# A change to a kernel

A Trainium2 kernel in raw Bass. Each change is traced through the code before it is run; then its result is given, and at the end why.

## The inputs

From the reference program:

~~~python
D_MODEL = 1024
BATCH = 1
SEQ = 256
DEPTH = 2
N_HEADS = 8
N_KV_HEADS = 2
HEAD_DIM = 64
ATTN_WIDTH = N_HEADS * HEAD_DIM
KV_WIDTH = N_KV_HEADS * HEAD_DIM
WINDOW = 128
ROT_DIM = HEAD_DIM // 4
ROPE_THETA = 500000.0
HGRN_HEADS = 4
HGRN_HEAD_DIM = 128
HGRN_WIDTH = HGRN_HEADS * HGRN_HEAD_DIM
CHUNK = 64
NORM_EPS = 1e-6
MASK_VALUE = -1e30
SPLITS = (ATTN_WIDTH, KV_WIDTH, KV_WIDTH, ATTN_WIDTH,
          HGRN_WIDTH, HGRN_WIDTH, HGRN_WIDTH, HGRN_WIDTH,
          D_MODEL, D_MODEL)
IN_WIDTH = 2 * ATTN_WIDTH + 2 * KV_WIDTH + 4 * HGRN_WIDTH + 2 * D_MODEL
DEPTH_2 = 1
N_ATT_HEADS = 8
ATT_WIDTH = N_ATT_HEADS * HEAD_DIM
Q_BLOCK = 128
CONV_WIDTH = 512
CONV_K = 3
N_GROUPS = 4
EXPERTS_PER_GROUP = 4
N_EXPERTS = N_GROUPS * EXPERTS_PER_GROUP
TOP_K_IN_GROUP = 2
D_EXPERT = 256
PLE_DIM = 256
EPS = 1e-6
NEG_INF = -1e30
PROJ_SIZES = (ATT_WIDTH, ATT_WIDTH, ATT_WIDTH, N_ATT_HEADS,
              CONV_WIDTH, CONV_WIDTH, CONV_WIDTH, D_MODEL, D_MODEL)
def setup_inputs(seed=0):
    out = dict(first_inputs(seed))
    for name, value in second_inputs(seed + 1).items():
        if name != "x":
            out[name + "_2"] = value
    return out
def setup_inputs(seed=0):
    import zlib
    import numpy as np
    out = dict(_drawn_inputs(seed))
    spreads = {}
    factors = {'attn_sinks': 8.0,
     'lb_logits': 6.515,
     'q_norm_g_2': 3.968,
     'k_norm_g_2': 4.785,
     'b_rg_2': 3.176,
     'b_re_2': 21.435,
     'ple_norm_g_2': 6.364}
    for name, (base, spread) in spreads.items():
        noise = np.random.default_rng([zlib.crc32(name.encode()), seed]).standard_normal(out[name].shape)
        drawn = base * np.exp(spread * noise) if base else spread * noise
        out[name] = __import__('jax').numpy.asarray(drawn.astype(out[name].dtype))
    for name, factor in factors.items():
        out[name] = (out[name] * factor).astype(out[name].dtype)
    return out
~~~

## The kernel

This version passes the check below. Parts that the changes do not touch are left out, as marked.

~~~python
from contextlib import ExitStack
import numpy as np
import concourse.bass as bass
from concourse import mybir
F32 = mybir.dt.float32
F32R = mybir.dt.float32r
I32 = mybir.dt.int32
U8 = mybir.dt.uint8
U32 = mybir.dt.uint32
ALU = mybir.AluOpType
ACT = mybir.ActivationFunctionType
AX = mybir.AxisListType.X
P = 128
TT = 2
D = 1024
HEAD = 64
KT = D // P
W = 512
# ... lines 19 to 27 left out
B1_TILES = []
# ... lines 29 to 33 left out
NT1 = len(B1_TILES)
# ... lines 35 to 84 left out
        self.first = first
        n = len(names)
        self.per = [(n + (p == first)) // 2 for p in range(2)]
    def turn(self, name, layer=0):
# ... lines 89 to 115 left out
def build(nc, A, out):
    ctx = ExitStack()
    with ctx:
# ... lines 119 to 122 left out
        raw = sb("raw", [P, RING, 2048])
        w_hi = sb("w_hi", [P, RING, 2048], F32R)
        w_lo = sb("w_lo", [P, RING, 2048], F32R)
        x = sb("x", [P, TT, D])
        xm = sb("xm", [P, TT * D])
        hT_hi = sb("hT_hi", [P, KT, TT * P], F32R)
        hT_lo = sb("hT_lo", [P, KT, TT * P], F32R)
# ... lines 130 to 154 left out
        ident = sb("ident", [P, P])
# ... lines 156 to 164 left out
        gain = sb("gain", [P, KT])
# ... lines 166 to 215 left out
        E = [xm[:, 0:1024], xm[:, 1024:2048]]
# ... lines 217 to 248 left out
        los = [w_lo[:, i, :] for i in range(RING)] + [w_lo3[:, :]]
# ... lines 250 to 253 left out
        def part(first, *shape):
# ... lines 255 to 257 left out
            out = small[:, first:first + n]
# ... lines 259 to 269 left out
        by_size, minus_at, before = part(582, 4), part(586, 4), part(594, 4)
# ... lines 271 to 280 left out
        aux = [ctx.enter_context(nc.psum_tensor(f"aux{i}", [P, 1024], F32)) for i in range(2)]
# ... lines 282 to 286 left out
        raw_loaded = [sem(f"raw_loaded{i}") for i in range(RING + 1)]
        hi_split, lo_split, tile_done = sem("hi_split"), sem("lo_split"), sem("tile_done")
# ... lines 289 to 295 left out
        hT_hi_ready, hT_lo_ready = sem("hT_hi_ready"), sem("hT_lo_ready")
        names = ("ident_ready", "iota_ready", "amask_ready", "cols_ready", "setup_pe", "lb_in", "lb_exp",
# ... lines 298 to 301 left out
                 "sinkexp_ready", "pT_ready", "z_ready", "g_ready", "gate_ready", "merged", "osq_ready", "oss_ready",
                 "ostd_ready", "b_ready", "bT_hi_ready", "bT_lo_ready", "a_ready", "aT_hi_ready", "aT_lo_ready",
                 "wf_zero", "wf_hi_ready", "wf_lo_ready", "f_bias_in", "f_abs", "f_exp", "cT_ready", "qsq_ready", "qss_ready",
                 "qstd_ready", "q2_ready", "y_ready", "x1_ready",
                 "pT_lo_ready", "x_part", "wr_ready", "logits_T_ready", "logits_ready", "xT_ready", "x_hi_ready", "x_lo_ready", "router_ready", "shift_ready", "exp_ready",
                 "ffn_gain_in", "iota_done", "consts_ready", "ghot_ready", "rank_ready", "total_ready", "order_ready", "pick_ready", "slot_diag_ready",
# ... lines 308 to 314 stand in the diff
        def tile_width(tile):
            return tile[2] * tile[4]
        rows = [("norm_w", A["norm_w"].rearrange("l (k c) -> (l k) c", c=P)),
                ("lb", A["lb_logits"].rearrange("l (k c) -> (l k) c", c=P)),
                ("hgrn", A["hgrn_norm_w"]),
                ("attn_norm", A["attn_norm_g_2"].rearrange("(k c) -> k c", c=P)),
# ... lines 321 to 328 left out
                dst = colrows[a:a + COL_COUNT[name], :]
                if src.shape[1] < P:
                    dst = dst.rearrange("r (two c) -> r two c", two=2)
                    src = src.unsqueeze(1).broadcast_to([1, 2, HEAD])
                engine.dma_start(dst, src).then_inc(loaded, 16)
# ... lines 334 to 339 stand in the diff
        def _(sp):
            def load(t, halves, sofar):
                sp.wait_ge(lo_split, sofar + 1)
                sp.sem_inc(S["load_begun"], 1)
                (dst, src), second = halves
                if t % NT1 in (0, 1):
                    sp.dma_start(dst, src).then_inc(S["half_loaded%d" % (t % NT1)], 16)
                    sp.sem_inc(raw_loaded[slot(t)], 16)
                else:
                    sp.dma_start(dst, src).then_inc(raw_loaded[slot(t)], 16)
                sp.dma_start(*second).then_inc(raw_loaded[slot(t)], 16)
            def halves(t, tile, layer=None):
                matrix, k0, nk, col, width = tile
                w = A[matrix] if layer is None else A[matrix][layer]
                src = w[k0 * P:(k0 + nk) * P, col:col + width].rearrange("(k p) n -> p k n", p=P)
                dst = raws[slot(t)][:, 0:nk * width].rearrange("p (k n) -> p k n", n=width)
                return [(dst[:, 0:nk // 2], src[:, 0:nk // 2]), (dst[:, nk // 2:nk], src[:, nk // 2:nk])]
            def load_late(t, halves_):
                if slot_before(t) in WHOLE_TILES:
                    sp.wait_ge(tile_done, RING + slot_before(t) + 1)
                elif slot_before(t) is not None:
                    sp.wait_ge(lo_split, RING + nth_split(slot_before(t)) + 1)
                else:
                    sp.wait_ge(S["router_ready"], 1)
                for dst, src in halves_:
                    sp.dma_start(dst, src).then_inc(raw_loaded[slot(t)], 16)
            def expert_halves(t, e, part):
                if part == "down":
                    src = A["w_down_2"][e].rearrange("(p k) n -> p (k n)", k=2)
                    return [(raws[slot(t)][:, i * D:(i + 1) * D], src[:, i * D:(i + 1) * D]) for i in range(2)]
                dst = raws[slot(t)].rearrange("p (m n) -> p m n", m=2)
                c = slice(part * D, (part + 1) * D)
# ... lines 372 to 383 stand in the diff
                sp.dma_start(bias[:, a:a + n], src.partition_broadcast(P)).then_inc(in_small, 16)
            sp.dma_start(wf[:], A["w_in_2"][:, 1536:1544].rearrange("(k p) n -> p k n", p=P)).then_inc(in_small, 16)
            sp.dma_start(wr[:, :, 0:4], A["w_rg_2"].rearrange("(k p) n -> p k n", p=P)).then_inc(in_small, 16)
            sp.dma_start(wr[:, :, 4:20], A["w_re_2"].rearrange("(k p) n -> p k n", p=P)).then_inc(in_small, 16)
            for i in range(NT2):
                load(T2 + i, halves(T2 + i, B2_TILES[i]), T2 + i)
                if i == 0:
                    sp.wait_ge(hT_lo_ready, 4 * KT)
                    sp.dma_start(fw, A["final_norm_w"].partition_broadcast(P)).then_inc(in_fw, 16)
                if i == 1:
                    sp.wait_ge(S["b_ready"], 2)
                    sp.dma_start(p_tok, A["p_2"].rearrange("(t p) n -> p t n", p=P)).then_inc(in_p, 16)
# ... lines 396 to 398 left out
            sp.wait_ge(S["order_ready"], 1)
            first = []
            for key in EXPERT_TILES:
                kind, s = key
                t = AT_TILE[key]
                if kind == "up0" and s < 4:
                    first.append(sp.value_load(order_i[0:1, s:s + 1], min_val=0, max_val=3))
                part = {"up0": 0, "up1": 1, "down": "down"}[kind]
                pieces = expert_halves(t, first[s % 4] * 4 + s // 4, part)
                if t == TM + 1:
                    sp.wait_ge(lo_split, RING + slot_before(t) + 1)
                    for half in range(2):
                        for dst, src in pieces:
                            c = slice(half * W, (half + 1) * W)
                            sp.dma_start(dst[:, c], src[:, c]).then_inc(S["first_loaded%d" % half], 16)
                    sp.sem_inc(raw_loaded[slot(t)], 32)
                else:
                    load_late(t, pieces)
            for i, tile in enumerate(group_tiles("w_pg_2", 0, W, KT) + group_tiles("w_pg_2", W, W, KT)):
                load_late(TG + i, halves(TG + i, tile))
            for i, (tt, a, b) in enumerate(OUT_PIECES):
                sp.wait_ge(S["final_ready"], i + 1)
                sp.dma_start(out[tt * P:(tt + 1) * P, a:b], x[:, tt, a:b]).then_inc(S["out_done"], 16)
            sp.wait_ge(S["out_done"], 16 * len(OUT_PIECES))
        @block.gpsimd
        def _(pool):
            angle_count = [0]
            def step(ins):
                angle_count[0] += 1
                ins.then_inc(S["angle_chain"], 1)
                pool.wait_ge(S["angle_chain"], angle_count[0])
            def rope_angles():
# ... lines 431 to 438 left out
                step(pool.tensor_scalar(rope_t[:, 1], rope_t[:, 1], 12582912.0, None, ALU.subtract))
# ... lines 440 to 451 left out
            pool.memset(ident[:], 0.0).then_inc(S["pool_chain"], 1)
# ... lines 453 to 485 left out
            pool.affine_select(out=sel3, in_=sel3, compare_op=ALU.not_equal, fill=-1.0, base=-64,
                               pattern=[[-1, 8], [0, P]], channel_multiplier=1).then_inc(S["selneg_ready"], 1)
            pool.affine_select(out=tri[:, 0:P], in_=tri[:, 0:P], compare_op=ALU.is_ge, fill=0.0, base=0,
                               pattern=[[1, P]], channel_multiplier=-1).then_inc(S["tri_ready"], 1)
# ... lines 490 to 494 left out
            def late_low(tt):
                return pool.tensor_tensor(of_x(x_lo, tt), x[:, tt, W:2 * W].rearrange("p (q k) -> p q k", k=KT),
                                          of_x(x_hi, tt).bitcast(F32), ALU.subtract).then_inc(S["x_lo_ready"], 1)
# ... lines 498 to 503 left out
            pool.tensor_tensor(hT_quarter[:, :, :], hT_hi[:, :, 192:256].bitcast(F32), hT_lo[:, :, 192:256].bitcast(F32), ALU.add
                               ).then_inc(S["quarter_ready"], 1)
        @block.tensor
        def _(pe):
            pe.sem_inc(tile_done, RING)
            for p in range(2):
                pe.sem_inc(mm_free[p], 1)
                pe.sem_inc(aux_free[p], 1)
# ... lines 512 to 519 left out
            def use_tile(t, sofar, body, n, width=2048, first_half=None):
                if first_half is None:
                    pe.wait_ge(lo_split, sofar + (RING + 1))
# ... lines 523 to 528 left out
            def first_products(dst, w, acts, acts_wait, first_half):
                for k in range(2):
                    if first_half == 1 and k == 0:
                        pe.wait_ge(S["first_quarter"], 1)
                    else:
                        pe.wait_ge(S["half_hi"], first_half)
# ... lines 535 to 540 left out
                pe.wait_ge(S["half_lo"], first_half)
                for k in range(2):
                    for c in range(4):
                        pe.matmul(dst[:, c * 256:(c + 1) * 256], w[1][:, k, c * P:(c + 1) * P], acts[0][:, k, :],
                                  start=False, stop=False, skip_group_check=True)
            def group_T(tiles, first, sofar, acts, turn, acts_wait=None, between=None, mid=None, first_half=None):
                pair, value = turn
                pe.wait_ge(mm_free[pair], value)
# ... lines 549 to 558 stand in the diff
                                pe.wait_ge(lo_split, sofar + (RING + 2))
                            if first_half is not None and j == 0 and k < 2:
                                if k == 0:
                                    first_products(mm[pair], parts, acts, acts_wait, first_half)
                                continue
                            if acts_wait is not None:
# ... lines 565 to 570 left out
                    use_tile(first + j, sofar + j, body, W, first_half=first_half)
                    if between is not None:
                        between(j)
            def group(tiles, first, sofar, lhs, turn, lhs_wait=None, between=None, mid=None, in_aux=False, first_half=None, mid_at=2):
# ... lines 575 to 577 left out
                for j, tile in enumerate(tiles):
# ... lines 579 to 581 left out
                    def body(parts):
                        for k in range(nk):
                            if first_half is not None and k == 0:
                                pe.wait_ge(S["half_lo"], first_half + j)
                            if first_half is not None and k == 2:
                                pe.wait_ge(lo_split, sofar + (RING + 1 + j))
                            if mid is not None and j == 0 and k == mid_at:
                                mid()
                            if lhs_wait is not None:
# ... lines 591 to 596 left out
                    use_tile(first + j, sofar + j, body, n, nk * n, first_half)
                    if between is not None:
# ... lines 599 to 605 left out
            def transposes(turn, blocks):
                ps = begin(turn)
                for i, b in enumerate(blocks):
                    last = pe.transpose(ps[:, i * P:(i + 1) * P], b, ident[:])
                end(turn, last)
            def x_transposes(turn, h, halves):
                if halves is not None:
                    pe.wait_ge(x_ready, halves)
                transposes(turn, [x[:, tt, k * P:(k + 1) * P] for k in range(4 * h, 4 * h + 4) for tt in range(TT)])
            def h_transposes(turn, n, halves, c):
# ... lines 616 to 624 left out
            hT, aT, bT = (hT_hi, hT_lo), (aT_hi, aT_lo), (bT_hi, bT_lo)
# ... lines 626 to 670 left out
            def keep_busy(times):
                for i in range(times):
                    pe.matmul(aux[0][:, W:W + P], ident[:], ident[:], start=True, stop=True)
            pe.wait_ge(S["ident_ready"], 1)
            keep_busy(4)
            pe.wait_ge(in_norm_w, 16)
            pe.transpose(mm[1][:, 0:2 * KT], colrows[0:2 * KT, :], ident[0:2 * KT, 0:2 * KT]).then_inc(S["setup_pe"], 1)
            keep_busy(2)
            pe.wait_ge(in_x[0], 16)
# ... lines 680 to 686 stand in the diff
            keep_busy(2)
            for L in range(2):
                def job(name):
                    return AUX1.turn(name, L)
                def level(j):
# ... lines 692 to 746 left out
                def col_transposes():
                    if L == 0:
                        pe.wait_ge(in_rows, 16 * 9)
                        pe.transpose(mm[1][:, W:W + N_COLS], colrows, ident[0:N_COLS, 0:N_COLS]).then_inc(S["setup_pe"], 1)
# ... lines 751 to 784 left out
                for i, name in enumerate(("o0", "o1")):
# ... lines 786 to 788 left out
                    if i == 0:
                        pe.sem_inc(aux_ready[AUX1.turn("O0")[0]], 1)
# ... lines 791 to 807 left out
            def scores2(u):
                if u == 0:
# ... lines 810 to 812 left out
                    pe.wait_ge(S["selneg_ready"], 1)
# ... lines 814 to 897 left out
            pe.wait_ge(lo_split, TM + RING + 1)
# ... lines 899 to 939 left out
            def up(s, part):
                t = AT_TILE["up%d" % part, s]
                if t in WHOLE_TILES:
                    pe.wait_ge(raw_loaded[slot(t)], 32 * loads_of(t))
                    if s == 3 and part == 0:
                        pe.wait_ge(S["quarter_ready"], 1)
                elif s > 0:
                    pe.wait_ge(lo_split, nth_split(t) + RING + 1)
# ... lines 948 to 961 left out
                for k in range(4):
                    if s == 0:
                        pe.wait_ge(hT_lo_ready, 6 * KT + 4 * part + k + 1)
                        if k < 3:
                            pe.wait_ge(S["quarter_lo"], 3 * part + k + 1)
                        else:
                            pe.wait_ge(lo_split, t + RING + 1)
# ... lines 969 to 985 left out
            def down(s):
                t = AT_TILE["down", s]
                pe.wait_ge(lo_split, nth_split(t) + RING + 1)
# ... lines 989 to 1062 left out
        def _(act):
            act.sem_inc(hi_split, RING)
# ... lines 1065 to 1068 left out
            def link(ins):
                chain[0] += 1
                ins.then_inc(S["act_chain"], 1)
                act.wait_ge(S["act_chain"], chain[0])
            def release(ins, free, value, event):
                ins.then_inc(free, 1)
                act.wait_ge(free, value + 1)
                act.sem_inc(event, 1)
            def hi(t, width, sofar, loads):
                act.wait_ge(raw_loaded[slot(t)], loads)
                act.wait_ge(tile_done, sofar + 1)
                act.activation(w_hi[:, slot(t), 0:width], raw[:, slot(t), 0:width], ACT.Copy).then_inc(hi_split, 1)
            def hi_in_halves(t, sofar, loads, stage):
                act.wait_ge(S["half_loaded%d" % (t % NT1)], stage * 16 + 16)
                act.wait_ge(tile_done, sofar + 1)
                act.activation(w_hi[:, slot(t), 0:1024], raw[:, slot(t), 0:1024], ACT.Copy).then_inc(S["half_hi"], 1)
                act.wait_ge(raw_loaded[slot(t)], loads)
                act.activation(w_hi[:, slot(t), 1024:2048], raw[:, slot(t), 1024:2048], ACT.Copy).then_inc(hi_split, 1)
            def squares(h, halves):
                if halves is not None:
                    act.wait_ge(x_ready, halves)
# ... lines 1090 to 1093 left out
                if h == 0:
                    link(act.activation(st[:, 4:6], st[:, 0:2], ACT.Identity, bias=one[:, 0:1], scale=1.0 / D))
            def root():
                for tt in range(TT):
                    ins = act.activation(st[:, 6 + tt:7 + tt], st[:, 2 + tt:3 + tt], ACT.Sqrt, bias=st[:, 4 + tt:5 + tt],
                                         scale=1.0 / D)
                ins.then_inc(std_ready, 1)
            def split_T(turn, h, gains, use):
                pair, value = turn
                act.wait_ge(aux_ready[pair], value)
                for k in range(4):
                    act.activation(hT_hi[:, 4 * h + k, :], aux[pair][:, k * 256:(k + 1) * 256], ACT.Copy,
                                   scale=gains[:, 4 * h + k:4 * h + k + 1]).then_inc(hT_hi_ready, 1)
            def split_H(turn, c):
                pair, value = turn
                act.wait_ge(aux_ready[pair], value)
                for j in range(2):
                    k = 4 * c + 2 * j
                    act.activation(hT_hi[:, k:k + 2, :].rearrange("p k t -> p (k t)"), aux[pair][:, j * W:(j + 1) * W], ACT.Copy
                                   ).then_inc(hT_hi_ready, 2)
# ... lines 1114 to 1121 left out
            def copy_out(dst, turn, width, event, func=ACT.Copy, **kw):
                pair, value = turn
                act.wait_ge(aux_ready[pair], value)
                ins = act.activation(dst, aux[pair][:, 0:width], func, **kw)
                release(ins, aux_free[pair], value, event)
# ... lines 1127 to 1142 stand in the diff
            squares(0, None)
            hi_in_halves(1, 1, 32, 0)
            split_T(AUX1.turn("N1"), 1, gain, 0)
            for L in range(2):
                def per(i):
                    return L * (32 * NT1 // RING) + 32 * (i // RING + 1)
                def layer_hi(i):
                    if i >= NT1:
                        hi_in_halves(i, L * NT1 + i, per(i), L + 1)
                    else:
                        hi(i, tile_width(B1_TILES[i]) if i < NT1 else 2048, L * NT1 + i, per(i))
# ... lines 1154 to 1161 left out
                def sigmoids():
# ... lines 1163 to 1165 left out
                    act.activation(kTh[:], fT, ACT.Sigmoid, scale=-1.0).then_inc(S["sig_ready"], 1)
                def logarithms():
                    for h in range(4):
                        c = slice(h * 256, (h + 1) * 256)
                        ins = act.activation(logf[:, c], E[0][:, c], ACT.Ln, scale=lcols[:, 4 + h:5 + h],
                                             bias=lcols[:, h:h + 1])
                    ins.then_inc(S["log_ready"], 1)
                def mm_out(name, dst, event, func=ACT.Copy):
                    pair, value = MM1.turn(name, L)
                    act.wait_ge(S["r_ready"], L + 1)
                    act.wait_ge(tile_done, L * NT1 + (LAST1[name] + RING + 1))
                    for tt in range(TT):
                        ins = act.activation(dst[:, tt, :], mm[pair][:, tt * W:(tt + 1) * W], func, scale=r[:, tt:tt + 1])
# ... lines 1179 to 1185 left out
                def quad_exp():
                    act.wait_ge(S["D_ready"], level_count("quad", L))
                    act.activation(fT, logf, ACT.Exp, scale=-1.0)
# ... lines 1189 to 1193 left out
                def kv_out():
                    pair, value = MM1.turn("kv", L)
                    act.wait_ge(S["k_taken"], L + 1)
                    for tt in range(TT):
                        ins = act.activation(v_sb[:, tt, :], mm[pair][:, tt * W + P:tt * W + 2 * P], ACT.Copy,
                                             scale=r[:, tt:tt + 1])
                    release(ins, mm_free[pair], value, S["v_ready"])
                def q_out():
                    pair, value = MM1.turn("q", L)
                    act.wait_ge(tile_done, L * NT1 + (LAST1["q"] + RING + 1))
# ... lines 1204 to 1221 left out
                def b_split():
                    pair, value = AUX1.turn("BT", L)
                    act.wait_ge(aux_ready[pair], value)
                    act.activation(bT_hi[:, :, :].rearrange("p a b -> p (a b)"), aux[pair][:, :], ACT.Copy,
                                   scale=lcols[:, 8:9]).then_inc(S["bT_hi_ready"], 1)
                def a_split():
                    act.wait_ge(S["a_ready"], L + 1)
                    act.activation(aT_hi[:, :, :], a_T, ACT.Copy).then_inc(S["aT_hi_ready"], 1)
                def spread_near():
                    act.wait_ge(S["near_ready"], L + 1)
                    for n in range(4):
                        rows_ = slice(32 * n, 32 * n + 32)
                        act.activation(acc[rows_, :].rearrange("p (i t) -> p i t", i=8)[:, :, rows_],
                                       near[rows_, :].rearrange("p (i t) -> p i t", i=8), ACT.Copy).then_inc(S["near_spread"], 1)
# ... lines 1236 to 1246 left out
                steps = {
# ... lines 1248 to 1266 left out
                    29: [lambda: act.wait_ge(S["gain_now"], L + 2), lambda: split_T(AUX1.turn("N0", L), 0, gain, L * 2 + 2),
# ... lines 1268 to 1281 left out
            act.activation(by_half(wf_hi), wf_twice, ACT.Copy).then_inc(S["wf_hi_ready"], 1)
# ... lines 1283 to 1285 left out
            def second_root():
# ... lines 1287 to 1290 left out
                act.activation(st[:, 6:8], st[:, 0:2], ACT.Sqrt, bias=one[:, 0:1], scale=1.0 / D).then_inc(std_ready, 1)
# ... lines 1292 to 1297 left out
            def gate(name, gates):
# ... lines 1299 to 1301 left out
                for tt in range(TT):
                    ins = act.activation(dst[:, tt * W:(tt + 1) * W], mm[pair][:, tt * W:(tt + 1) * W], ACT.Sigmoid,
                                         scale=r[:, tt:tt + 1])
# ... lines 1305 to 1309 left out
            def head_norm(i, name):
# ... lines 1311 to 1313 left out
                for tt in range(TT):
                    ins = act.activation(E[0][:, tt * W:(tt + 1) * W], mm[pair][:, tt * W:(tt + 1) * W], ACT.Square,
                                         scale=r[:, tt:tt + 1])
# ... lines 1317 to 1322 left out
            def split_out(dst, name, width, event):
                pair, value = AUX2.turn(name)
                act.wait_ge(aux_ready[pair], value)
                act.activation(dst, aux[pair][:, 0:width], ACT.Copy).then_inc(event, 1)
            def unit_high(u):
                pair, value = AUX2.turn(f"V{u}")
                act.wait_ge(aux_ready[pair], value)
                act.activation(unit_of(aT_hi, u), unit_psum(aux[pair], u), ACT.Copy).then_inc(S["aT_hi_ready"], 1)
            def y_split():
                act.wait_ge(S["y_ready"], 1)
                act.activation(bT_hi[:, :, :].rearrange("p a b -> p (a b)"), kTh[:], ACT.Copy).then_inc(S["bT_hi_ready"], 1)
# ... lines 1334 to 1352 left out
            def hi_late(t):
                if t in WHOLE_TILES:
                    return
                act.wait_ge(raw_loaded[slot(t)], 32 * loads_of(t))
# ... lines 1357 to 1360 left out
                act.activation(his[slot(t)], raws[slot(t)], ACT.Copy).then_inc(hi_split, 1)
# ... lines 1362 to 1404 left out
            def gathered_high(pair_):
                act.wait_ge(S["gather_ready"], pair_ + 1)
                for kk in (2 * pair_, 2 * pair_ + 1):
                    act.activation(hT_hi[:, kk, :], mm[kk // 4][:, kk % 4 * 256:(kk % 4 + 1) * 256], ACT.Copy,
                                   scale=ffn_gain[:, kk:kk + 1]).then_inc(hT_hi_ready, 1)
# ... lines 1410 to 1443 left out
            def eT_high(s):
                act.wait_ge(S["eT_ready"], s + 1)
                dst, src = eT_part(bT_hi if s % 2 else aT_hi, s)
                act.activation(dst, src, ACT.Copy).then_inc(S["eT_hi_ready"], 1)
            def y_high(w, c):
                cs = slice(c * W, (c + 1) * W)
                act.activation(y_hi[w][:, cs], mm[w][:, cs], ACT.Copy).then_inc(S["y_hi_ready"], 1)
# ... lines 1451 to 1472 left out
            for kk in range(KT):
                if kk % 2 == 0:
                    act.wait_ge(S["tail_T_ready"], kk // 2 + 1)
                act.activation(hT_hi[:, kk, :], tail_T(kk), ACT.Copy, scale=gains_of("ple_norm")[:, kk:kk + 1]
                               ).then_inc(hT_hi_ready, 1)
# ... lines 1478 to 1483 left out
            for tt in range(TT):
                act.activation(pg[:, tt, 0:W], aux[0][:, tt * W:(tt + 1) * W], ACT.Sigmoid, scale=r[:, tt:tt + 1]
                               ).then_inc(S["pg_ready"], 1)
            for i, (tt, a, b) in enumerate(LAST_PIECES):
# ... lines 1488 to 1491 left out
                act.activation(pg[:, tt, W + a:W + b], last_out[i], ACT.Sigmoid, scale=r[:, tt:tt + 1]
                               ).then_inc(S["pg_ready"], 1)
        @block.vector
        def _(dve):
            chain = [0]
            def link(ins):
                chain[0] += 1
                ins.then_inc(S["dve_chain"], 1)
                dve.wait_ge(S["dve_chain"], chain[0])
            def release(ins, free, value, event=None):
                ins.then_inc(free, 1)
                dve.wait_ge(free, value + 1)
                if event is not None:
                    dve.sem_inc(event, 1)
            def tt_(out_, a, b, op):
                return dve.tensor_tensor(out_, a, b, op)
# ... lines 1508 to 1514 left out
            def hold(ins):
                setup_count[0] += 1
                ins.then_inc(S["setup_chain"], 1)
                dve.wait_ge(S["setup_chain"], setup_count[0])
# ... lines 1519 to 1532 left out
            dve.sem_inc(lo_split, RING)
            def low(t, width, sofar):
                dve.wait_ge(hi_split, sofar + RING + 1)
                tt_(w_lo[:, slot(t), 0:width], raw[:, slot(t), 0:width], w_hi[:, slot(t), 0:width].bitcast(F32), ALU.subtract
                    ).then_inc(lo_split, 1)
            def low_first_half(t, n):
                dve.wait_ge(S["half_hi"], n + 1)
                tt_(w_lo[:, slot(t), 0:1024], raw[:, slot(t), 0:1024], w_hi[:, slot(t), 0:1024].bitcast(F32), ALU.subtract
                    ).then_inc(S["half_lo"], 1)
            def low_second_half(t, sofar):
                dve.wait_ge(hi_split, sofar + RING + 1)
                tt_(w_lo[:, slot(t), 1024:2048], raw[:, slot(t), 1024:2048], w_hi[:, slot(t), 1024:2048].bitcast(F32), ALU.subtract
                    ).then_inc(lo_split, 1)
            link(dve.memset(one[:, 0:1], EPS))
            link(dve.memset(one[:, 1:2], 1.0))
            dve.sem_inc(S["consts_ready"], 1)
# ... lines 1549 to 1556 left out
            dve.sem_inc(S["gain_now"], 1)
            level_masks()
            def compute_r(v):
                dve.wait_ge(std_ready, v + 1)
                link(dve.reciprocal(r[:], st[:, 6:8]))
                dve.sem_inc(S["r_ready"], 1)
# ... lines 1563 to 1574 left out
            def scaled(dst, turn, done, event):
                pair, value = turn
                dve.wait_ge(tile_done, done)
                ins = tt_(by_4(dst), by_4(mm[pair][:, :]), rB4, ALU.mult)
                release(ins, mm_free[pair], value, event)
            def rest_T(turn, h, gains, use):
                pair, value = turn
                dve.wait_ge(aux_ready[pair], value)
                for k in range(4):
                    kk = 4 * h + k
                    if k % 2 == 0:
                        dve.wait_ge(hT_hi_ready, use * KT + (kk + 2))
                    dve.scalar_tensor_tensor(out=hT_lo[:, kk, :], in0=aux[pair][:, k * 256:(k + 1) * 256],
                                             scalar=gains[:, kk:kk + 1], in1=hT_hi[:, kk, :].bitcast(F32),
                                             op0=ALU.mult, op1=ALU.subtract).then_inc(hT_lo_ready, 1)
                dve.wait_ge(hT_lo_ready, use * KT + (4 * h + 4))
                dve.sem_inc(aux_free[pair], 1)
# ... lines 1592 to 1602 left out
            def softmax_in(u, n, turn, sinks):
# ... lines 1604 to 1612 left out
                ins = tt_(dst, src, mask_of(u, sinks is None), ALU.add)
                release(ins, aux_free[pair], value)
                link(dve.tensor_reduce(ast[:, 0, a:a + nh], dst, AX, ALU.max))
                if sinks is not None:
# ... lines 1617 to 1619 left out
                if sinks is not None:
                    link(tt_(paired(ast[:, 3, a:a + nh]), hs, paired(ast[:, 1, a:a + nh]), ALU.add))
                    dve.sem_inc(S["sinkexp_in"], 1)
                dve.sem_inc(S["S_ready"], 1)
            def softmax_norm(u, n, sinks):
# ... lines 1625 to 1627 left out
                if sinks is not None:
# ... lines 1629 to 1634 left out
            def merge(turn, done, gate, c, n, other=None):
                pair, value = turn
                dve.wait_ge(tile_done, done)
# ... lines 1638 to 1641 left out
                if other is not None:
                    link(tt_(mine, mine, by_half_of(other, c), ALU.add))
                    dve.sem_inc(S["merged"], 1)
            def rest_H(turn, c, use):
                pair, value = turn
                dve.wait_ge(aux_ready[pair], value)
                for j in range(2):
                    k = 4 * c + 2 * j
                    dve.wait_ge(hT_hi_ready, use * KT + (k + 2))
                    tt_(hT_lo[:, k:k + 2, :].rearrange("p k t -> p (k t)"), aux[pair][:, j * W:(j + 1) * W],
                        hT_hi[:, k:k + 2, :].rearrange("p k t -> p (k t)").bitcast(F32), ALU.subtract).then_inc(hT_lo_ready, 2)
                dve.wait_ge(hT_lo_ready, use * KT + (4 * c + 4))
                dve.sem_inc(aux_free[pair], 1)
            def add_x(turn, done, c, banks=mm, free=mm_free):
                pair, value = turn
                dve.wait_ge(tile_done, done)
                cs = slice(c * W, (c + 1) * W)
# ... lines 1659 to 1681 stand in the diff
                dve.sem_inc(x_ready, 1)
            low_first_half(1, 1)
            rest_T(AUX1.turn("N1"), 1, gain, 0)
            low_second_half(1, 1)
            def take_cols():
                dve.wait_ge(S["setup_pe"], 2)
                hold(dve.tensor_copy(cols[:], mm[1][:, W:W + N_COLS]))
                dve.sem_inc(S["cols_ready"], 1)
# ... lines 1690 to 1692 left out
                tt_(hst[:, 8:12], lb0, hst[:, 16:20], ALU.subtract)
                hold(tt_(hst[:, 12:16], lb1, hst[:, 16:20], ALU.subtract))
                dve.sem_inc(S["lb_in"], 1)
            def bounds():
# ... lines 1697 to 1701 left out
                tt_(lcols_all[:, 0, 0:4], lower, lower, ALU.subtract)
                dve.tensor_copy(lcols_all[:, 0, 8:9], cols[:, COL_AT["hgrn"]:COL_AT["hgrn"] + 1])
                hold(dve.memset(lcols_all[:, 0, 4:8], 1.0))
                hold(tt_(lcols_all[:, 0, 4:8], lcols_all[:, 0, 4:8], lcols_all[:, 0, 0:4], ALU.subtract))
                dve.wait_ge(in_sinks, 16)
            def later_gains():
                a = COL_AT["norm_w"]
                for layer in range(2):
                    dve.tensor_copy(gains_all[:, layer, :], cols[:, a + layer * KT:a + (layer + 1) * KT])
# ... lines 1711 to 1715 left out
                hold(tt_(lcols_all[:, 1, 0:4], hst[:, 16:20], lower, ALU.subtract))
                hold(ts_(lcols_all[:, 1, 4:8], lcols_all[:, 1, 0:4], -1.0, ALU.mult, 1.0, ALU.add))
            for L in range(2):
                def layer_low(i):
                    if i >= NT1:
                        low_first_half(i, L * 2 + (i - NT1 + 2))
                        low_second_half(i, L * NT1 + i)
                    else:
                        low(i, tile_width(B1_TILES[i]) if i < NT1 else 2048, L * NT1 + i)
# ... lines 1725 to 1734 left out
                dve.sem_inc(S["layer_cols"], 1)
                sinks = lcols[:, LAYER_COLS - 8:LAYER_COLS]
                def by_feature_out(name, dst, event=None):
                    scaled(dst, MM1.turn(name, L), L * NT1 + (LAST1[name] + RING + 1), event)
                def f_clamp():
# ... lines 1740 to 1742 left out
                    dve.sem_inc(S["fT_ready"], 1)
# ... lines 1744 to 1755 left out
                def quad_diffs():
                    p4 = pre[:, :].rearrange("p (n m) -> p n m", m=4)
                    mid = E[0][:, 0:256].unsqueeze(2)
# ... lines 1759 to 1766 left out
                def level_diffs(j):
                    m = 1 << (j - 1)
                    e = E[j % 2 == 0]
                    if j < 8:
# ... lines 1771 to 1773 left out
                        mid = pv_[:, :, 0, m - 1:m].broadcast_to([P, nb, m])
# ... lines 1775 to 1798 left out
                def take_level(j):
                    pair, value = AUX1.turn(f"L{j}", L)
                    dve.wait_ge(aux_ready[pair], value)
                    dve.sem_inc(S["level_seen"], 1)
# ... lines 1803 to 1829 left out
                def k_rope():
                    pair, value = MM1.turn("kv", L)
                    dve.wait_ge(tile_done, L * NT1 + (LAST1["kv"] + RING + 1))
# ... lines 1833 to 1836 left out
                    dve.sem_inc(S["k_taken"], 1)
# ... lines 1838 to 1842 left out
                def hgrn_norm():
# ... lines 1844 to 1846 left out
                    dve.sem_inc(S["oss_ready"], 1)
# ... lines 1848 to 1864 left out
                def a_rest():
                    dve.wait_ge(S["aT_hi_ready"], L + 1)
                    tt_(aT_lo[:, :, :], a_T, aT_hi[:, :, :].bitcast(F32), ALU.subtract).then_inc(S["aT_lo_ready"], 1)
# ... lines 1868 to 1873 left out
                def unit_out(u):
# ... lines 1875 to 1878 left out
                    if u == 2:
                        dve.sem_inc(S["a_ready"], 1)
                def next_gain():
                    link(dve.tensor_copy(gain[:].unsqueeze(1), gains_all[:, L + 1:L + 2, :]))
                    dve.sem_inc(S["gain_now"], 1)
# ... lines 1884 to 1887 left out
                steps = {
# ... lines 1889 to 1908 left out
                    28: [lambda: add_x(AUX1.turn("O0", L), L * NT1 + (LAST1["o0"] + RING + 1), 0, aux, aux_free),
                         lambda: dve.sem_inc(x_ready, 1), next_gain],
# ... lines 1911 to 2302 left out
~~~

## The check

Each version is built for the chip and then run in the instruction-level simulator with its race detector on. The run must end, and the outputs must be finite and agree with the reference within bounds. A version can fail by a data race, a semaphore race, a deadlock, NaN or inf, wrong values, a read of memory that it has not written, or a refusal by the build. The simulator fills memory that was never written with NaN and refuses most reads of bytes that still belong to an earlier tile.

## Change 1, to the kernel above

~~~diff
--- before.py
+++ after.py
@@ -308,7 +308,7 @@
                  "weights_ready", "slots_ready", "slots_taken", "gather_ready", "ple_done", "ple_taken",
                  "pick_T_ready", "quarter_ready", "sil_ready", "hid_ready", "eT_ready", "eT_hi_ready", "eT_lo_ready", "y_hi_ready", "y_lo_ready",
                  "scatter_ready", "y_half", "tail_T_ready", "pg_half",
-                 "pg_ready", "final_ready", "out_done", "selneg_ready", "tri_ready", "setup_chain", "angle_chain", "level_seen", "load_begun", "first_loaded0", "first_loaded1", "quarter_hi", "quarter_lo", "half_loaded0", "half_loaded1", "first_quarter", "x_half_T", "half_hi", "half_lo",
+                 "pg_ready", "final_ready", "out_done", "selneg_ready", "tri_ready", "setup_chain", "angle_chain", "level_seen", "load_begun", "first_loaded0", "first_loaded1", "quarter_hi", "quarter_lo", "half_loaded0", "half_loaded1", "first_piece", "high_0", "first_quarter", "x_half_T", "half_hi", "half_lo",
                  "dve_chain", "act_chain", "pool_chain")
         S = {n: sem(n) for n in names}
         block = ctx.enter_context(nc.Block())
@@ -334,6 +334,8 @@
         def load_x(engine, h):
             c = slice(h * W, (h + 1) * W)
             engine.dma_start(x[:, :, c], A["x"].rearrange("(t p) d -> p t d", p=P)[:, :, c]).then_inc(in_x[h], 16)
+        def first_T(k):
+            return aux[0][:, 0:256] if k == 1 else aux[1][:, k * 256:(k + 1) * 256]
         def by_half_of(t, c):
             return t[:, 4 * c:4 * c + 4, :].rearrange("p k t -> p (k t)")
         @block.sync
@@ -372,12 +374,18 @@
                 return [(dst[:, i], A[m][e].rearrange("(p k) n -> p (k n)", k=KT)[:, c])
                         for i, m in enumerate(("w_gate_2", "w_up_2"))]
             load_x(sp, 0)
+            first, second = halves(0, B1_TILES[0], 0)
+            sp.wait_ge(lo_split, 1)
+            sp.sem_inc(S["load_begun"], 1)
+            for k in range(2):
+                sp.dma_start(first[0][:, k], first[1][:, k]).then_inc(S["first_piece"] if k == 0 else S["half_loaded0"], 16)
+            sp.sem_inc(raw_loaded[0], 16)
+            sp.dma_start(*second).then_inc(raw_loaded[0], 16)
+            load_x(sp, 1)
             for layer in range(2):
                 for i in range(NT1):
-                    load(i, halves(i, B1_TILES[i], layer), layer * NT1 + i)
-                    if i == 0:
-                        if layer == 0:
-                            load_x(sp, 1)
+                    if (layer, i) != (0, 0):
+                        load(i, halves(i, B1_TILES[i], layer), layer * NT1 + i)
             for h in range(2):
                 sp.dma_start(f_bias[64 * h:64 * h + 8, :], A["b_f_2"].unsqueeze(1)).then_inc(S["f_bias_in"], 16)
             for a, n, src in ((8, 4, A["b_rg_2"]), (12, 16, A["b_re_2"])):
@@ -549,10 +557,10 @@
                 for j in range(len(tiles)):
                     def body(parts):
                         for k in range(4):
+                            if mid is not None and j == 0 and k == 2:
+                                mid()
                             if first_half is not None and j == 0 and k == 2:
                                 pe.wait_ge(lo_split, sofar + (RING + 1))
-                            if mid is not None and j == 0 and k == 2:
-                                mid()
                             if first_half is not None and j == 1 and k == 0:
                                 pe.wait_ge(S["half_lo"], first_half + 1)
                             if first_half is not None and j == 1 and k == 2:
@@ -680,7 +688,7 @@
             begin((1, 1))
             for k in range(4):
                 for tt in range(TT):
-                    last = pe.transpose(aux[1][:, k * 256 + tt * P:k * 256 + (tt + 1) * P], x[:, tt, k * P:(k + 1) * P], ident[:])
+                    last = pe.transpose(first_T(k)[:, tt * P:(tt + 1) * P], x[:, tt, k * P:(k + 1) * P], ident[:])
                 if k == 1:
                     last.then_inc(S["x_half_T"], 1)
             end((1, 1), last)
@@ -1127,16 +1135,16 @@
             def gains_of(name):
                 return cols[:, COL_AT[name]:COL_AT[name] + KT]
             act.wait_ge(S["gain_now"], 1)
-            def first_high(k):
-                act.activation(hT_hi[:, k, :], aux[1][:, k * 256:(k + 1) * 256], ACT.Copy, scale=gain[:, k:k + 1]).then_inc(hT_hi_ready, 1)
+            def first_high(k, done=hT_hi_ready):
+                act.activation(hT_hi[:, k, :], first_T(k), ACT.Copy, scale=gain[:, k:k + 1]).then_inc(done, 1)
             act.wait_ge(S["x_half_T"], 1)
-            first_high(0)
-            first_high(1)
-            act.wait_ge(S["half_loaded0"], 16)
+            first_high(0, S["high_0"])
+            act.wait_ge(S["first_piece"], 16)
             act.activation(w_hi[:, 0, 0:W], raw[:, 0, 0:W], ACT.Copy).then_inc(S["first_quarter"], 1)
             act.wait_ge(aux_ready[1], 1)
             first_high(2)
             first_high(3)
+            act.wait_ge(S["half_loaded0"], 16)
             act.activation(w_hi[:, 0, W:1024], raw[:, 0, W:1024], ACT.Copy).then_inc(S["half_hi"], 1)
             act.wait_ge(raw_loaded[0], 32)
             act.activation(w_hi[:, 0, 1024:2048], raw[:, 0, 1024:2048], ACT.Copy).then_inc(hi_split, 1)
@@ -1659,23 +1667,24 @@
                 ins = tt_(x[:, :, cs], x[:, :, cs], banks[pair][:, :].rearrange("p (t n) -> p t n", t=TT), ALU.add)
                 release(ins, free[pair], value)
             def first_low(k):
-                dve.wait_ge(hT_hi_ready, k + 1)
-                dve.scalar_tensor_tensor(out=hT_lo[:, k, :], in0=aux[1][:, k * 256:(k + 1) * 256], scalar=gain[:, k:k + 1],
+                dve.scalar_tensor_tensor(out=hT_lo[:, k, :], in0=first_T(k), scalar=gain[:, k:k + 1],
                                          in1=hT_hi[:, k, :].bitcast(F32), op0=ALU.mult, op1=ALU.subtract).then_inc(hT_lo_ready, 1)
             dve.wait_ge(S["x_half_T"], 1)
-            dve.wait_ge(hT_hi_ready, 2)
+            link(dve.tensor_scalar(hT_hi[:, 1, :], first_T(1), gain[:, 1:2], None, ALU.mult))
+            dve.wait_ge(S["high_0"], 1)
+            dve.sem_inc(hT_hi_ready, 2)
             first_low(0)
             first_low(1)
             dve.wait_ge(S["first_quarter"], 1)
             tt_(w_lo[:, 0, 0:W], raw[:, 0, 0:W], w_hi[:, 0, 0:W].bitcast(F32), ALU.subtract)
+            dve.wait_ge(S["half_hi"], 1)
+            tt_(w_lo[:, 0, W:1024], raw[:, 0, W:1024], w_hi[:, 0, W:1024].bitcast(F32), ALU.subtract).then_inc(S["half_lo"], 1)
             dve.wait_ge(aux_ready[1], 1)
             dve.wait_ge(hT_hi_ready, 4)
             first_low(2)
             first_low(3)
             dve.wait_ge(hT_lo_ready, 4)
             dve.sem_inc(aux_free[1], 1)
-            dve.wait_ge(S["half_hi"], 1)
-            tt_(w_lo[:, 0, W:1024], raw[:, 0, W:1024], w_hi[:, 0, W:1024].bitcast(F32), ALU.subtract).then_inc(S["half_lo"], 1)
             low_second_half(0, 0)
             for h in range(2):
                 dve.wait_ge(in_x[h], 16)
~~~

### Trace

1. The diff, hunk by hunk:
   - Names: semaphores `first_piece` and `high_0` are added.
   - Helper: `first_T(k)` gives `aux[0][:, 0:256]` for k = 1, else the old quarter of `aux[1]`.
   - SP: layer 0's tile 0 is loaded outside `load`. Its first half goes as two DMAs, on `first_piece` and `half_loaded0`; `load_x(sp, 1)` follows.
   - PE `group_T`: `mid()` moves ahead of the `lo_split` wait at j = 0, k = 2.
   - PE first transposes: the destination becomes `first_T(k)`.
   - ACT: `first_high(0)` signals `high_0`, `first_high(1)` goes, and `half_loaded0` is awaited later.
   - DVE: it writes `hT_hi[:, 1, :]` itself, adds 2 to `hT_hi_ready`, and does the second weight quarter before `first_low(2)`.

2. SP. `load(0, ..., 0)` waited `lo_split` for 1, incremented `load_begun`, issued the first half on `half_loaded0` (+16), added 16 to `raw_loaded[0]`, and issued the second half on `raw_loaded[0]`. The new lines keep the wait, `load_begun`, the +16 and the second half. `first[0][:, k]` is `[P, 512]`, raw columns 0:512 for k = 0 and 512:1024 for k = 1, taking the tile as four blocks of 512, which ACT's 0:W and W:1024 match. `half_loaded0` still gets exactly 16, so `stage * 16 + 16` in later layers stays right. The loop skips only (0, 0), and x's second half is still queued after that tile.

3. Can ACT read a weight quarter before it lands? Columns 0:W wait `first_piece` for 16; W:1024 wait `half_loaded0` for 16; 1024:2048 wait `raw_loaded[0]` for 32, of which 16 is the immediate increment and 16 the DMA. Of this tile's three DMAs, each full 16 belongs to one, on a semaphore that the other two do not raise, so neither of them can fill the count. DVE reads the raw quarters after `first_quarter` and `half_hi`, which ACT raises after those waits. Closed.

4. PSUM banks. Each `aux` tensor is 1024 fp32, two banks. k = 0 uses `aux[1]` bank 0, k = 1 `aux[0]` bank 0, k = 2 and 3 `aux[1]` bank 1. After `x_half_T`, ACT reads `aux[1]` bank 0, DVE reads `aux[0]` bank 0, and PE writes `aux[1]` bank 1: three different banks. `keep_busy` writes `aux[0][:, W:W + P]`, columns 512 to 639, the second bank of `aux[0]`, so the `keep_busy(2)` after `end` does not meet DVE. The Trainium skill's collision rule is by bank and quadrant, and no pair shares one here. `first_low(0)` reads `aux[1]` bank 0 after `high_0`, when ACT has finished. `first_low(2)` and `first_low(3)` read bank 1 after `aux_ready[1]` and `hT_hi_ready` 4.

5. Who next overwrites `aux[0][:, 0:256]`? `begin((1, 1))` guards only pair 1, while `aux_free[0]` holds its initial 1. If N1 takes pair 0 at value 1, `begin` would let it in at once. The question is whether DVE may still be reading `first_T(1)`. The moved `mid()` is a plausible place for those transposes; the call is left out. At j = 0, `first_products` runs at k = 0 and `continue` skips k = 0 and 1, so all products of those k's precede `mid()`. It contains `pe.wait_ge(S["half_lo"], first_half)`, whose first increment DVE issues after `first_low(1)`. Also, the `hT_lo[:, 1, :]` products belong to that block, behind its `acts_wait`. `hT_lo_ready` reaching 2 means `first_low(1)` has finished. The earlier `tensor_scalar` reader is completed by `link`. So `mid` there is ordered after both reads; the old `lo_split` wait was not the only guard.

6. Does `mid` need `lo_split` for anything else? That wait protects `w_lo` columns 1024:2048, first read by the k = 2 matmuls, and it still stands before them. If `mid` waits for x's second half, that load is behind no PE result. `x_ready` on DVE follows `low_second_half` and the x loads, and no PE result later than the first transposes. No cycle is seen.

7. `hT_hi_ready`. Before, ACT gave four single increments. Now DVE gives 2, and ACT gives one each for k = 2 and 3, with nothing ordering ACT's pair against DVE's 2. A wait for 1 or 2 could therefore be met by the wrong pair. Printed waits: DVE waits for 4 after its own 2, which needs both of ACT's. `rest_T` waits for 6 and 8. ACT's N1 increments in `split_T` come after `aux_ready`, from transposes that step 5 puts behind `hT_lo_ready` 2, hence after DVE's +2. The body of PE's `acts_wait` is left out. The printed `up` waits on `hT_lo_ready` alone for k, though its operands include the high part; a low-part wait of that kind would cover both. No printed wait is ambiguous.

8. Does `hT_lo_ready` still imply the high part? `first_low(0)` follows `high_0`, completion of ACT's write of slice 0. `first_low(1)` follows `link`, which waits for completion of DVE's own write of slice 1, so the same-engine read-after-write hazard in the Trainium skill is met by a semaphore. Slices 2 and 3 follow the wait for 4. Totals reach 4 on both semaphores as before.

9. The new operand: `tensor_scalar(hT_hi[:, 1, :], first_T(1), gain[:, 1:2], None, ALU.mult)` has one PSUM input, a `[P, 1]` SBUF scalar and a 4-byte SBUF output, legal on VectorE. `gain` is announced by `gain_now` from DVE itself earlier. float32r outputs from DVE are already used for `hT_lo` and `w_lo`. Since low is in·gain minus the stored high value, the split adds up whichever engine made the high part.

10. Is there a new cycle on DVE, which now waits `half_hi` before `aux_ready[1]`? ACT raises `half_hi` after `first_piece`, `aux_ready[1]` and `half_loaded0`; none needs a later DVE instruction. PE finishes the eight transposes without DVE. `aux_free[1]` is still raised after `hT_lo_ready` 4, when all readers of `aux[1]` are done.

11. Two semaphores are added; the total cannot be formed from the printed lines. The riskiest access is the reuse of `aux[0]` bank 0 after `first_T(1)`, closed by the waits in `first_products` before `mid()`. The remaining doubt is an unseen low-count wait on `hT_hi_ready`. The forecast is a pass.

Verdict before the run: it passes the check (chance of passing: 76 in 100).

### Result

The version passed the check.

## Why change 1 passed

A near version failed with a data race:

~~~text
PsumBankConflict: PSUM bank conflict (core 0): DVE READ(aux1) and the earlier Activation READ(aux1) both use PSUM bank 6, partitions 0-31, and nothing orders them: the earlier instruction is Activation instruction #3 and engine DVE is only synchronized with Activation instructions through #0.
Prior Instruction I-5708 : ACT Activation wait:S[x_half_T]>=1 out=[dt.float32r@sb_hT_hi_set:[[2048, 128], [1, 256]]] in=[dt.float32@aux1_set:[[1024, 128], [1, 256]], 0, dt.float32@sb_gain_set:[[8, 128], [1, 1]], 0] func=ActivationFunctionType.Copy  update:S[hT_hi_ready]++1
[cut]
~~~

From that version to this one:

~~~diff
--- before.py
+++ after.py
@@ -309,5 +309,5 @@
                  "pick_T_ready", "quarter_ready", "sil_ready", "hid_ready", "eT_ready", "eT_hi_ready", "eT_lo_ready", "y_hi_ready", "y_lo_ready",
                  "scatter_ready", "y_half", "tail_T_ready", "pg_half",
-                 "pg_ready", "final_ready", "out_done", "selneg_ready", "tri_ready", "setup_chain", "angle_chain", "level_seen", "load_begun", "first_loaded0", "first_loaded1", "quarter_hi", "quarter_lo", "half_loaded0", "half_loaded1", "first_piece", "first_quarter", "x_half_T", "half_hi", "half_lo",
+                 "pg_ready", "final_ready", "out_done", "selneg_ready", "tri_ready", "setup_chain", "angle_chain", "level_seen", "load_begun", "first_loaded0", "first_loaded1", "quarter_hi", "quarter_lo", "half_loaded0", "half_loaded1", "first_piece", "high_0", "first_quarter", "x_half_T", "half_hi", "half_lo",
                  "dve_chain", "act_chain", "pool_chain")
         S = {n: sem(n) for n in names}
@@ -335,4 +335,6 @@
             c = slice(h * W, (h + 1) * W)
             engine.dma_start(x[:, :, c], A["x"].rearrange("(t p) d -> p t d", p=P)[:, :, c]).then_inc(in_x[h], 16)
+        def first_T(k):
+            return aux[0][:, 0:256] if k == 1 else aux[1][:, k * 256:(k + 1) * 256]
         def by_half_of(t, c):
             return t[:, 4 * c:4 * c + 4, :].rearrange("p k t -> p (k t)")
@@ -687,5 +689,5 @@
             for k in range(4):
                 for tt in range(TT):
-                    last = pe.transpose(aux[1][:, k * 256 + tt * P:k * 256 + (tt + 1) * P], x[:, tt, k * P:(k + 1) * P], ident[:])
+                    last = pe.transpose(first_T(k)[:, tt * P:(tt + 1) * P], x[:, tt, k * P:(k + 1) * P], ident[:])
                 if k == 1:
                     last.then_inc(S["x_half_T"], 1)
@@ -1134,8 +1136,8 @@
                 return cols[:, COL_AT[name]:COL_AT[name] + KT]
             act.wait_ge(S["gain_now"], 1)
-            def first_high(k):
-                act.activation(hT_hi[:, k, :], aux[1][:, k * 256:(k + 1) * 256], ACT.Copy, scale=gain[:, k:k + 1]).then_inc(hT_hi_ready, 1)
+            def first_high(k, done=hT_hi_ready):
+                act.activation(hT_hi[:, k, :], first_T(k), ACT.Copy, scale=gain[:, k:k + 1]).then_inc(done, 1)
             act.wait_ge(S["x_half_T"], 1)
-            first_high(0)
+            first_high(0, S["high_0"])
             act.wait_ge(S["first_piece"], 16)
             act.activation(w_hi[:, 0, 0:W], raw[:, 0, 0:W], ACT.Copy).then_inc(S["first_quarter"], 1)
@@ -1666,10 +1668,10 @@
                 release(ins, free[pair], value)
             def first_low(k):
-                dve.wait_ge(hT_hi_ready, k + 1)
-                dve.scalar_tensor_tensor(out=hT_lo[:, k, :], in0=aux[1][:, k * 256:(k + 1) * 256], scalar=gain[:, k:k + 1],
+                dve.scalar_tensor_tensor(out=hT_lo[:, k, :], in0=first_T(k), scalar=gain[:, k:k + 1],
                                          in1=hT_hi[:, k, :].bitcast(F32), op0=ALU.mult, op1=ALU.subtract).then_inc(hT_lo_ready, 1)
             dve.wait_ge(S["x_half_T"], 1)
-            dve.tensor_scalar(hT_hi[:, 1, :], aux[1][:, 256:512], gain[:, 1:2], None, ALU.mult).then_inc(hT_hi_ready, 1)
-            dve.wait_ge(hT_hi_ready, 2)
+            link(dve.tensor_scalar(hT_hi[:, 1, :], first_T(1), gain[:, 1:2], None, ALU.mult))
+            dve.wait_ge(S["high_0"], 1)
+            dve.sem_inc(hT_hi_ready, 2)
             first_low(0)
             first_low(1)
~~~

The place most easily broken was the pair of reads that follow `x_half_T`. Both ACT and DVE are released by that one semaphore, and no wait orders ACT's `first_high(0)` against DVE's new `tensor_scalar`. In the near version both read `aux1`: ACT columns 0:256, DVE `aux[1][:, 256:512]`. With 512 fp32 to a 2 KiB bank these share one bank, and the message names exactly that: "DVE READ(aux1) and the earlier Activation READ(aux1) both use PSUM bank 6".

The rule is in the message and in the Trainium skill's PSUM page: two engines may not be in one bank and quadrant at once, reads against reads included.

In this version `first_T(1)` is `aux[0][:, 0:256]`, so the two unordered reads lie in different banks. `dve.wait_ge(S["high_0"], 1)` then puts DVE's `first_low(0)`, which does read that bank of `aux1`, after ACT's read. The kernel before the change was protected because ACT did both `first_high(0)` and `first_high(1)`, and DVE waited `hT_hi_ready` for 2 before reading.

The `high_0` semaphore also stops `hT_hi_ready` from going above 2 before slices 0 and 1 are written: DVE adds 2 only after its own linked write and ACT's. ACT's increments for slices 2 and 3 could still bring it to exactly 2 first.

On a chip. No chip run of this version is shown, and a pass in the simulator leaves that open.

The trace in hindsight. Step 4 decided it: it gave the three engines three different banks, and the run agrees. Step 7 is right that nothing orders ACT's pair against DVE's 2: ACT issues `first_high(2)` after `act.wait_ge(aux_ready[1], 1)` and after its `first_quarter` work, while DVE's +2 follows only `high_0` and its own link. It is also right that no printed wait is ambiguous, since none of them is for 1 or 2. Step 5 rests on the left-out `mid()` call and `acts_wait` lines, step 7 on the left-out body of PE's wait. The pass settles both for the simulator, and the semaphore count left open in step 11.

To carry over. When work on a PSUM tensor is moved from one engine to another behind the same semaphore, work out the bank of each read, and check that any two unordered reads by different engines are in different banks or quadrants.
